# A change to a kernel

A Trainium2 kernel in raw Bass. Each change is traced through the code before it is run; then its result is given, and at the end why.

## The inputs

From the reference program:

~~~python
D_MODEL = 1024
BATCH = 1
SEQ = 512
DEPTH = 2
DEC_BATCH = 1
DEC_SEQ = 64
PAST_LEN = 128
CHUNK = 64
N_META = 16
N_AB = (DEPTH + 1) // 2
N_POOL = DEPTH // 2
A_HEADS = 4
A_DK = 128
A_DV = 128
A_KW = A_HEADS * A_DK
A_VW = A_HEADS * A_DV
B_HEADS = 4
B_DH = 128
B_QW = B_HEADS * B_DH
IDX_HEADS = 4
IDX_DIM = 64
TOPK_MAX = 256
Q_BLOCK = 128
MIX_W = A_VW + B_QW
IN_SPLITS = (A_KW, A_KW, A_VW, A_VW, B_QW, B_DH, B_DH, IDX_HEADS * IDX_DIM, IDX_DIM, IDX_HEADS)
IN_COLS = sum(IN_SPLITS)
ROPE_THETA = 500000.0
ROT_FRAC = 4
POOL_WINDOWS = (2, 4, 8, 16)
POOL_GROUP = D_MODEL // len(POOL_WINDOWS)
POOL_HIST = max(POOL_WINDOWS) - 1
D_FF = 2816
RMS_EPS = 1e-6
NEG_BIG = -1e30
kernel_name = 'hybrid_streaming_hgrn2_dsa_pool_step'
_drawn_inputs = setup_inputs
def setup_inputs(seed: int = 0) -> dict:
    key = jax.random.key(seed)
    ks = jax.random.split(key, 25)
    f32 = jnp.float32
    def nrm(k, shape, scale=1.0):
        return jax.random.normal(k, shape, f32) * scale
    def gain(k, shape):
        return 1.0 + 0.05 * jax.random.normal(k, shape, f32)
    return {
        'x_prompt': nrm(ks[0], (BATCH, SEQ, D_MODEL)),
        'x_sample': nrm(ks[1], (DEC_BATCH, DEC_SEQ, D_MODEL)),
        'cache_k': nrm(ks[2], (N_AB, DEC_BATCH, PAST_LEN, B_DH)),
        'cache_v': nrm(ks[3], (N_AB, DEC_BATCH, PAST_LEN, B_DH)),
        'cache_ki': nrm(ks[4], (N_AB, DEC_BATCH, PAST_LEN, IDX_DIM)),
        'state_hgrn': nrm(ks[5], (N_AB, DEC_BATCH, A_HEADS, A_DK, A_DV), 0.5),
        'state_pool': nrm(ks[6], (N_POOL, DEC_BATCH, POOL_HIST, D_MODEL)),
        'meta_tokens': nrm(ks[7], (N_META, D_MODEL)),
        'norm_ffn1': gain(ks[8], (DEPTH, D_MODEL)),
        'ffn1_wg': nrm(ks[9], (DEPTH, D_MODEL, D_FF), D_MODEL ** -0.5),
        'ffn1_wu': nrm(ks[10], (DEPTH, D_MODEL, D_FF), D_MODEL ** -0.5),
        'ffn1_wd': nrm(ks[11], (DEPTH, D_FF, D_MODEL), D_FF ** -0.5),
        'norm_mix': gain(ks[12], (DEPTH, D_MODEL)),
        'norm_ffn2': gain(ks[13], (DEPTH, D_MODEL)),
        'ffn2_wg': nrm(ks[14], (DEPTH, D_MODEL, D_FF), D_MODEL ** -0.5),
        'ffn2_wu': nrm(ks[15], (DEPTH, D_MODEL, D_FF), D_MODEL ** -0.5),
        'ffn2_wd': nrm(ks[16], (DEPTH, D_FF, D_MODEL), D_FF ** -0.5),
        'ab_w_in': nrm(ks[17], (N_AB, D_MODEL, IN_COLS), D_MODEL ** -0.5),
        'ab_w_out': nrm(ks[18], (N_AB, MIX_W, D_MODEL), MIX_W ** -0.5),
        'hgrn_lb_logits': nrm(ks[19], (N_AB, A_KW), 0.5),
        'hgrn_out_norm': gain(ks[20], (N_AB, A_VW)),
        'attn_q_norm': gain(ks[21], (N_AB, B_DH)),
        'attn_k_norm': gain(ks[22], (N_AB, B_DH)),
        'pool_w': nrm(ks[23], (N_POOL, len(POOL_WINDOWS), POOL_GROUP, POOL_GROUP), POOL_GROUP ** -0.5),
        'pool_scale': gain(ks[24], (N_POOL, D_MODEL)),
    }
def setup_inputs(seed=0):
    import zlib
    import numpy as np
    out = dict(_drawn_inputs(seed))
    spreads = {}
    factors = {'state_hgrn': 6.342,
     'hgrn_out_norm': 3.187,
     'attn_q_norm': 8.0,
     'norm_ffn2': 3.29,
     'pool_scale': 4.641}
    for name, (base, spread) in spreads.items():
        noise = np.random.default_rng([zlib.crc32(name.encode()), seed]).standard_normal(out[name].shape)
        drawn = base * np.exp(spread * noise) if base else spread * noise
        out[name] = __import__('jax').numpy.asarray(drawn.astype(out[name].dtype))
    for name, factor in factors.items():
        out[name] = (out[name] * factor).astype(out[name].dtype)
    return out
~~~

## The kernel

This version passes the check below. Parts that the changes do not touch are left out, as marked.

~~~python
from contextlib import ExitStack
import numpy as np
# ... lines 3 to 8 stand in the diff
D_MODEL, D_FF = 1024, 2816
SEQ, N_META, N_SAMPLE, PAST = 512, 16, 64, 128
N_PROMPT = SEQ + N_META
MAIN = 512
TAIL = N_PROMPT - MAIN
NT = N_PROMPT + N_SAMPLE
HALF = NT // 2
SMP0, TAIL0 = MAIN, MAIN + N_SAMPLE
DC = D_MODEL // P
FC = D_FF // P
HEADS, DH = 4, 128
IDX_HEADS, IDX_DIM = 4, 64
# ... lines 21 to 26 left out
ROPE_THETA = 500000.0
POOL_WINDOWS = (2, 4, 8, 16)
POOL_HIST = 15
# ... lines 30 to 36 stand in the diff
WIDTH = [144, 272, 400, 528, 528]
LEVELS = [64, 32, 16, 8, 4, 2, 1]
# ... lines 39 to 42 left out
FFN_OF_STAGE = {0: 0, 2: 1, 3: 2, 5: 3}
UNIT0 = {0: 0, 1: FFN_UNITS, 2: FFN_UNITS + IN_UNITS + OUT_UNITS}
UNIT0[3] = UNIT0[2] + FFN_UNITS
UNIT0[5] = UNIT0[3] + FFN_UNITS
def build(nc, d):
    with ExitStack() as ctx:
        def sb(name, shape, dt=F32):
            return ctx.enter_context(nc.sbuf_tensor(name, shape, dt))
        def sem(name):
# ... lines 52 to 58 stand in the diff
        rnorm = sb("rnorm", [P, NT])
        act_out = sb("act_out", [P, 2, NT])
        ones = sb("ones", [P, P])
        ident = sb("ident", [P, P])
        eps = sb("eps", [P, 1])
# ... lines 64 to 70 stand in the diff
            assert top[0] <= ARENA, top[0]
            return arena[:, top[0] - n:top[0]]
# ... lines 73 to 131 left out
        ps = ctx.enter_context(nc.psum_tensor("ps", [P, 8, 512], F32))
        psf = ps[:, :, :].rearrange("p b n -> p (b n)")
        def state(i):
# ... lines 135 to 142 stand in the diff
        resid_done = sem("resid_done")
        square_done = sem("square_done")
        sumsq_zero = sem("sumsq_zero")
        sumsq_done = sem("sumsq_done")
        sumall_done = sem("sumall_done")
        root_done = sem("root_done")
        rnorm_done = sem("rnorm_done")
        normed_done = sem("normed_done")
        dve_step = sem("dve_step")
        act_step = sem("act_step")
        pool_step = sem("pool_step")
        names = """vw_in ai_in ab_in rope_in state_in vw_mm vw_evac ai_mm ai_evac raw_evac perm_mm rope_done
# ... lines 155 to 159 left out
            pool_in hist_zero ue_done pwin_done pool_mm out_sem y_out kperm_mm qperm_done ao_free""".split()
        s = {n: sem(n) for n in names}
# ... lines 162 to 184 stand in the diff
            sync.wait_ge(s["y_out"], 16 * DC)
        @block.gpsimd
        def _(pool):
            g = nc.gpsimd
            def link(ins):
                nonlocal_step[0] += 1
                ins.then_inc(pool_step, 1)
                pool.wait_ge(pool_step, nonlocal_step[0])
            nonlocal_step = [0]
            pool.dma_start(ident[:], d["ident"]).then_inc(consts_in, 16)
            pool.dma_start(mask_bits[:], d["masks"]).then_inc(consts_in, 16)
# ... lines 196 to 201 stand in the diff
            pool.dma_start(ropes, d["rope_idx"]).then_inc(s["rope_in"], 16)
# ... lines 203 to 205 left out
            pool.dma_start(d["v"][:, 0:4], vb[:, 0:4]).then_inc(s["out_sem"], 16)
            pool.dma_start(d["v"][0:ROWS[4], 4], vb[0:ROWS[4], 4]).then_inc(s["out_sem"], 16)
            pool.wait_ge(s["rope_done"], 3)
            pool.dma_start(ropes, d["rope_head"]).then_inc(s["rope_in"], 16)
            pool.dma_start(d["ki"], kit[0:IDX_DIM]).then_inc(s["out_sem"], 16)
            pool.wait_ge(s["gate_l1"], 1)
            link(g.tensor_scalar(gate_b, zf, 0.0, None, ALU.min))
            g.tensor_tensor(gate_b, gate_b, gate_a, ALU.subtract).then_inc(s["gate_min"], 1)
            pool.wait_ge(s["gate_min"], 1)
            g.tensor_tensor(ka, gate_b, zf, ALU.subtract).then_inc(s["gate_min"], 1)
# ... lines 216 to 222 left out
            g.tensor_tensor(zf, gate_a, gate_b, ALU.add).then_inc(s["gate_logf"], 1)
# ... lines 224 to 227 left out
            for n, (kind, hp, h) in enumerate(DECAYS):
# ... lines 229 to 240 left out
                elif kind == "k":
                    for lo, w in ((0, P), (SMP0, N_SAMPLE), (TAIL0, TAIL)):
# ... lines 243 to 245 left out
                        last = g.tensor_tensor(ev, bv[:, :, :, w - 1:w].to_broadcast([P, 2, cols // w, w]), bv,
                                               ALU.subtract)
                    last.then_inc(s["diff_done"], 1)
            pool.wait_ge(s["rope_done"], 4)
            pool.dma_start(d["k"], kt).then_inc(s["out_sem"], 16)
            pool.wait_ge(s["state_done"], 5)
# ... lines 252 to 257 stand in the diff
            pool.dma_start(ue[:, :, N_PROMPT + POOL_HIST:PS0], d["state_pool"]).then_inc(s["pool_in"], 16)
            g.memset(ue[:, :, 0:POOL_HIST], 0.0).then_inc(s["hist_zero"], 1)
# ... lines 260 to 265 stand in the diff
            a = nc.scalar
            steps = [0]
            def link(ins):
                steps[0] += 1
                ins.then_inc(act_step, 1)
                act.wait_ge(act_step, steps[0])
            def halves(bank):
                return ps[:, bank:bank + 2, 0:HALF]
            def split(ap):
                return ap.rearrange("p (b n) -> p b n", b=2)
            def root_of(stage):
# ... lines 277 to 300 stand in the diff
                    act.wait_ge(sumsq_done, c - 1)
                a.activation(square[:, c % 2, :], resid[:, c, :], ACT.Square).then_inc(square_done, 1)
            root_of(0)
            ffn(0)
            U = UNIT0[1] + 2
# ... lines 306 to 313 left out
            for n, dst in enumerate((kit, qit[:, 0], qit[:, 1])):
                act.wait_ge(unit_done, U + n + 1)
                a.activation(split(dst), halves(2 * (n % 2)), ACT.Copy).then_inc(s["raw_evac"], 1)
            for t in range(TILES):
                act.wait_ge(s["ai_mm"], t + 1)
                a.activation(va[0:ROWS[t], t], ps[0:ROWS[t], 4 + t % 2, :], ACT.Copy).then_inc(s["ai_evac"], 1)
            n = 0
            for t in range(TILES):
                for h in range(IDX_HEADS):
# ... lines 323 to 325 left out
                    bank = 4 + 2 * (n % 2)
                    a.activation(relu_sc[0:ROWS[t], n % 2, 0:WIDTH[t]],
                                 psf[0:ROWS[t], bank * 512:bank * 512 + WIDTH[t]], ACT.Relu,
                                 scale=IDX_DIM ** -0.5).then_inc(s["relu_done"], 1)
                    n += 1
            act.wait_ge(unit_done, U + 3 + 1)
            a.activation(split(kt), halves(2), ACT.Copy).then_inc(s["raw_evac"], 1)
            a.activation(split(square[:, 0, :]), halves(2), ACT.Square).then_inc(s["qk_sq"], 1)
# ... lines 334 to 354 left out
            a.activation(rqs[:, 0:4], ps[:, 4, 0:16].rearrange("p (t h) -> p t h", t=4), ACT.Sqrt, bias=eps[:, 0:1],
                         scale=1.0 / DH)
            a.activation(rqs[0:ROWS[4], 4], ps[0:ROWS[4], 4, 16:20], ACT.Sqrt, bias=eps[0:ROWS[4], 0:1],
                         scale=1.0 / DH).then_inc(s["qroot_done"], 1)
# ... lines 359 to 405 left out
            for h in range(HEADS):
                if h >= 2:
                    act.wait_ge(s["osum_mm"], h - 1)
                a.activation(square[:, h % 2, :], zf[:, h], ACT.Square).then_inc(s["osq_done"], 1)
# ... lines 410 to 417 left out
            for t in range(TILES):
# ... lines 419 to 424 left out
                for c, (kw, kc, parts) in enumerate(key_chunks(t)):
# ... lines 426 to 428 left out
                    for lo, n in parts:
                        last = a.activation(probs_t[0:kw, c, :, lo:lo + n],
                                            ps[0:kw, 4 + ev % 2, :].rearrange("p (h n) -> p h n", h=HEADS)[:, :, lo:lo + n],
                                            ACT.Copy)
                    last.then_inc(s["pt_evac"], 1)
                    ev += 1
                act.wait_ge(s["pv_mm"], t + 1)
# ... lines 436 to 451 stand in the diff
            def halves(bank):
                return ps[:, bank:bank + 2, 0:HALF]
            def split(ap):
                return ap.rearrange("p (b n) -> p b n", b=2)
            def norm(stage, write=None):
                dve.wait_ge(root_done, stage + 1)
# ... lines 458 to 496 stand in the diff
                if c:
# ... lines 498 to 503 stand in the diff
            link(v.reciprocal(lb_shift, lb_e))
            link(v.tensor_tensor(lb_e, lb_e, lb_shift, ALU.mult))
            link(v.tensor_tensor(lb, lb_e, lb_e, ALU.subtract))
            link(v.tensor_scalar(lb_free, lb, -1.0, 1.0, ALU.mult, ALU.add))
# ... lines 508 to 515 stand in the diff
                v.tensor_tensor(x, x, act_out[:, 0, :], ALU.add).then_inc(s["rope_done"], 1)
            dve.wait_ge(s["rope_in"], 16)
# ... lines 518 to 521 left out
            for t in range(TILES):
                r, w = ROWS[t], WIDTH[t]
                for h in range(IDX_HEADS):
                    dve.wait_ge(s["relu_done"], n + 1)
                    if h == 0:
                        if t == 0:
                            dve.wait_ge(s["vw_evac"], TILES)
                        ins = v.tensor_scalar(score[0:r, t, 0:w], relu_sc[0:r, n % 2, 0:w], wi[0:r, t, 0:1], None,
                                              ALU.mult)
                    else:
                        ins = v.scalar_tensor_tensor(score[0:r, t, 0:w], relu_sc[0:r, n % 2, 0:w],
                                                     wi[0:r, t, h:h + 1], score[0:r, t, 0:w], ALU.mult, ALU.add)
                    ins.then_inc(s["isc_acc"], 1)
# ... lines 535 to 624 left out
            dve.wait_ge(s["out_sem"], 16 * 4)
            for i in range(6):
                dve.wait_ge(s["delta_mm"], i + 1)
                src = states_hi[:, 2] if i == 5 else state(max(i - 1, 0))
# ... lines 629 to 640 left out
            for h in range(HEADS):
# ... lines 642 to 644 left out
                v.tensor_tensor(normed[:, h, :], zf[:, h], rnorm[:], ALU.mult).then_inc(s["oa_done"], 1)
                dve.wait_ge(s["oa_done"], h + 1)
            for t in range(TILES):
                r, w = ROWS[t], WIDTH[t]
                for h in range(HEADS):
# ... lines 650 to 652 left out
                    bank = 2 * (h % 2)
# ... lines 654 to 656 left out
                    v.tensor_scalar(nbias[0:r, h:h + 1], mx[0:r, h:h + 1], rq[0:r, t, h:h + 1], -1.0, ALU.mult,
                                    ALU.mult).then_inc(s["masked_done"], 1)
                    dve.wait_ge(s["masked_done"], t * HEADS + h + 1)
                for h in range(HEADS):
                    dve.wait_ge(s["exp_done"], t * HEADS + h + 1)
# ... lines 662 to 671 stand in the diff
                if c == 0:
                    dve.wait_ge(unit_done, UNIT0[3] + FFN_UNITS + 2)
                    dve.wait_ge(resid_done, 2 + DC * 4)
                for lo, n, dst in ((0, MAIN, PP0), (TAIL0, TAIL, PP0 + MAIN), (SMP0, N_SAMPLE, PS0)):
                    v.scalar_tensor_tensor(ue[:, c, dst:dst + n], resid[:, c, lo:lo + n], gains[:, 4, c:c + 1],
                                           rnorm[:, lo:lo + n], ALU.mult, ALU.mult).then_inc(s["ue_done"], 1)
# ... lines 678 to 682 left out
            for gi, w in enumerate(POOL_WINDOWS):
                cs = slice(2 * gi, 2 * gi + 2)
                src, step, k = ue[:, cs], 1, 0
                while step < w:
# ... lines 687 to 689 left out
                    src, step, k = dst, 2 * step, k + 1
                dst = bufs[k % 2][:, cs]
                link(v.tensor_tensor(dst[:, :, PP0:PP0 + 16], src[:, :, PP0:PP0 + 16],
                                     inv_cnt[:, gi:gi + 1, :].to_broadcast([P, 2, 16]), ALU.mult))
                link(v.tensor_scalar(dst[:, :, PP0 + 16:UE], src[:, :, PP0 + 16:UE], 1.0 / w, None, ALU.mult))
                for lo, n, at in ((0, MAIN, PP0), (TAIL0, TAIL, PP0 + MAIN), (SMP0, N_SAMPLE, PS0)):
# ... lines 696 to 701 stand in the diff
                r = split(resid[:, c, :])
                v.scalar_tensor_tensor(r, halves(4 * (c % 2)), pscale[:, c:c + 1], r, ALU.mult, ALU.add) \
                    .then_inc(resid_done, 1)
                if c % 2:
                    for b in range(2):
                        add_squares(DC * 5, c - 1, b)
            norm(5)
            dve.wait_ge(s["out_sem"], 16 * 8)
            ffn(5, last=True)
        @block.tensor
        def _(pe):
            mm = nc.tensor.matmul
            def arrived(unit, b, i=0):
                pe.wait_ge(weights_in[b], 16 * (i + unit // 2 + 1))
            def sum_squares(stage):
                pe.wait_ge(sumsq_done, DC * (stage + 1))
                for hf in range(2):
                    last = mm(ps[:, 2 + hf, 0:HALF], ones[:], square_sum[:, hf * HALF:(hf + 1) * HALF], start=True,
                              stop=True)
                last.then_inc(sumall_done, 1)
            def product(bank, w, x, k, n):
                for hf in range(2):
# ... lines 724 to 753 stand in the diff
            mm(ps[:, 7, 0:2], ones[:], ones[:, 0:2], start=True, stop=True).then_inc(unit_done, 2)
            sum_squares(0)
            ffn(0)
            U = UNIT0[1]
            x = normed
            def cols(t):
                return slice(t * P, t * P + ROWS[t])
            pe.wait_ge(normed_done, 2 * DC)
# ... lines 762 to 769 left out
            def in_unit(n):
# ... lines 771 to 776 left out
                last.then_inc(unit_done, 1)
# ... lines 778 to 804 left out
            for t in range(TILES):
                for h in range(IDX_HEADS):
                    if n >= 2:
                        pe.wait_ge(s["relu_done"], n - 1)
                    bank = 4 + 2 * (n % 2)
# ... lines 810 to 920 left out
            for t in range(TILES):
                r = ROWS[t]
                for h in range(HEADS):
# ... lines 924 to 928 left out
                    bank = 2 * (h % 2)
# ... lines 930 to 995 left out
NORMED = {0: 0, 1: 1, 2: 2, 3: 3, 5: 4}
# ... lines 997 to 1004 left out
        last = mm(ps[0:ROWS[t], 4, 4 * t + h:4 * t + h + 1], square[:, (h + 1) % 2, t * P:t * P + ROWS[t]],
                  ones[:, 0:1], start=True, stop=True)
# ... lines 1007 to 1009 left out
def rope_tables(dim, heads_in_chunk):
    half = dim // 8
    inv = (np.float32(ROPE_THETA) ** (-np.arange(half, dtype=np.float32) / np.float32(half))).astype(np.float32)
# ... lines 1013 to 1025 left out
    return table.astype(np.float32), np.eye(P, dtype=np.float32)[perm]
def shape_constants():
# ... lines 1028 to 1030 left out
    src, dst = i[:, None], i[None, :]
# ... lines 1032 to 1049 left out
def kernel(**inputs):
# ... lines 1051 to 1057 left out
    w_in = i["ab_w_in"][0]
    c = np.cumsum((0, 512, 512, 512, 512, 512, 128, 128, 256, 64, 4))
    aq, af, ai, ag, bq, bk, bv, bqi, bki, bw = (w_in[:, c[n]:c[n + 1]] for n in range(10))
    gains = np.stack([i["norm_ffn1"][0], i["norm_mix"][0], i["norm_ffn2"][0],
# ... lines 1062 to 1105 left out
~~~

## The check

Each version is built for the chip and then run in the instruction-level simulator with its race detector on. The run must end, and the outputs must be finite and agree with the reference within bounds. A version can fail by a data race, a semaphore race, a deadlock, NaN or inf, wrong values, a read of memory that it has not written, or a refusal by the build. The simulator fills memory that was never written with NaN and refuses most reads of bytes that still belong to an earlier tile.

## Change 1, to the kernel above

~~~diff
--- before.py
+++ after.py
@@ -3,6 +3,10 @@
 import concourse.bass as bass
 from concourse import mybir
 F32 = mybir.dt.float32
+F16 = mybir.dt.float16
+U32 = mybir.dt.uint32
+AXIS_X = mybir.AxisListType.X
+ALL_MAX = bass.bass_isa.ReduceOp.max
 ACT = mybir.ActivationFunctionType
 ALU = mybir.AluOpType
 P = 128
@@ -30,7 +34,10 @@
 FFN_UNITS = FC + DC
 IN_UNITS = 20
 OUT_UNITS = DC
-WSLOT = FC * P
+UP_W, DN_W = 2 * DC * P, FC * P
+WSLOT = DN_W
+EXPONENT = 0x7F800000
+TINY = 2.0 ** -100
 VW = DH + IDX_HEADS
 TILES = 5
 ROWS = [P, P, P, P, N_SAMPLE + TAIL]
@@ -52,7 +59,16 @@
             return ctx.enter_context(nc.semaphore(name))
         resid = sb("resid", [P, DC, NT])
         normed = sb("normed", [P, DC, NT])
+        normed16 = normed[:, :, :].rearrange("p c n -> p (c n)").bitcast(F16) \
+            .rearrange("p (a c n) -> p a c n", a=2, c=DC)
         wslot = sb("wslot", [P, 2, WSLOT])
+        scales = sb("scales", [P, 160])
+        gmax, gall, gexp, inv_x = (scales[:, 6 * i:6 * i + 6] for i in range(4))
+        gains16 = scales[:, 24:72].rearrange("p (s c) -> p s c", s=6)
+        wmax, wall, wexp, wdown, wscale, wback = (scales[:, 72 + 2 * i:74 + 2 * i] for i in range(6))
+        hmax = scales[:, 84:84 + FC]
+        hmax1, hall, hexp, hdown, hscale, inv_h = (scales[:, 106 + i:107 + i] for i in range(6))
+        gscale = scales[:, 112:118]
         square = sb("square", [P, 2, NT])
         square_sum = sb("square_sum", [P, NT])
         root = sb("root", [P, NT])
@@ -64,7 +80,10 @@
         gains = sb("gains", [P, 6, DC])
         ARENA = 31900
         arena = sb("arena", [P, ARENA])
-        hidden = arena[:, 0:FC * NT].rearrange("p (f n) -> p f n", f=FC)
+        HN = FC * NT
+        hidden16 = arena[:, 0:HN].bitcast(F16).rearrange("p (a f n) -> p a f n", a=2, f=FC)
+        hidden = arena[:, HN:2 * HN].rearrange("p (f n) -> p f n", f=FC)
+        w16 = arena[:, 2 * HN:2 * HN + 2 * WSLOT].bitcast(F16).rearrange("p (b a n) -> p b a n", b=2, a=2)
         top = [0]
         def take(n):
             top[0] += n
@@ -135,8 +154,20 @@
             return states_lo[:, i] if i < 3 else states_hi[:, i - 3]
         consts_in = sem("consts_in")
         resid_in = sem("resid_in")
+        gains_in = sem("gains_in")
         weights_in = [sem("weights_in0"), sem("weights_in1")]
         unit_done = sem("unit_done")
+        gmax_done, gall_done, gscale_done = sem("gmax_done"), sem("gall_done"), sem("gscale_done")
+        wmax_done = sem("wmax_done")
+        wall_done = sem("wall_done")
+        wexp_done, wdown_done = sem("wexp_done"), sem("wdown_done")
+        wscale_done = sem("wscale_done")
+        wback_done = sem("wback_done")
+        whigh_done = sem("whigh_done")
+        wlow_done = sem("wlow_done")
+        hmax_done, hall_done, hscale_done = sem("hmax_done"), sem("hall_done"), sem("hscale_done")
+        hhigh_done, hlow_done = sem("hhigh_done"), sem("hlow_done")
+        scaled_done, nhigh_done = sem("scaled_done"), sem("nhigh_done")
         ones_set = sem("ones_set")
         hid_done = sem("hid_done")
         silu_done = sem("silu_done")
@@ -162,23 +193,36 @@
         block = ctx.enter_context(nc.Block())
         @block.sync
         def _(sync):
+            sync.dma_start(gains[:], d["gains"]).then_inc(gains_in, 16)
             sync.dma_start(resid[:], d["x"]).then_inc(resid_in, 16)
-            sync.dma_start(gains[:], d["gains"]).then_inc(resid_in, 16)
-            def load_units(src, unit0, n, width):
-                with sync.Fori(0, n // 2) as i:
+            def load(src, u, b, width):
+                sync.dma_start(wslot[:, b, 0:width], src[bass.ds(u, 1)].rearrange("u p n -> (u p) n")) \
+                    .then_inc(weights_in[b], 16)
+            def load_units(src, unit0, n, width, first=0):
+                with sync.Fori(first // 2, n // 2) as i:
                     for b in range(2):
                         sync.wait_ge(unit_done, 2 * i + unit0 + b + 1)
-                        sync.dma_start(wslot[:, b, 0:width], src[bass.ds(2 * i + b, 1)].rearrange("u p n -> (u p) n")) \
-                            .then_inc(weights_in[b], 16)
-            def load_ffn(f, stage):
-                load_units(d["w_up"][f], UNIT0[stage], FC, 2 * DC * P)
-                load_units(d["w_dn"][f], UNIT0[stage] + FC, DC, FC * P)
-            load_ffn(0, 0)
-            load_units(d["w_in"], UNIT0[1], IN_UNITS, DC * P)
+                        load(src, 2 * i + b, b, width)
+            def load_split(src, ffn_unit0, n, width, first=0):
+                with sync.Fori(first // 2, n // 2) as i:
+                    for b in range(2):
+                        sync.wait_ge(wlow_done, 2 * i + ffn_unit0 + b + 1)
+                        load(src, 2 * i + b, b, width)
+            def load_ffn(f, first=0):
+                load_split(d["w_up"][f], f * FFN_UNITS, FC, 2 * DC * P, first)
+                load_split(d["w_dn"][f], f * FFN_UNITS + FC, DC, FC * P)
+            load_ffn(0)
+            for b in range(2):
+                sync.wait_ge(wlow_done, FFN_UNITS + b + 1)
+                load(d["w_in"], b, b, DC * P)
+            load_units(d["w_in"], UNIT0[1], IN_UNITS, DC * P, first=2)
             load_units(d["w_out"], UNIT0[1] + IN_UNITS, OUT_UNITS, DC * P)
-            load_ffn(1, 2)
-            load_ffn(2, 3)
-            load_ffn(3, 5)
+            for b in range(2):
+                sync.wait_ge(unit_done, UNIT0[2] + b + 1)
+                load(d["w_up"][1], b, b, 2 * DC * P)
+            load_ffn(1, first=2)
+            load_ffn(2)
+            load_ffn(3)
             with sync.Fori(0, DC) as i:
                 sync.wait_ge(resid_done, i + 2 + 5 * DC + 1)
                 sync.dma_start(d["y"][:, bass.ds(i, 1), :], resid[:, bass.ds(i, 1), :]).then_inc(s["y_out"], 16)
@@ -196,6 +240,29 @@
             pool.dma_start(smalls[:, 40:44], d["lb_logits"]).then_inc(consts_in, 16)
             pool.dma_start(cgain, d["cgain"]).then_inc(consts_in, 16)
             pool.dma_start(pscale, d["pool_scale"]).then_inc(consts_in, 16)
+            def all_max(n, done):
+                b = done
+                pool.wait_ge(wmax_done, n + 1)
+                pool.wait_ge(gmax_done, 1)
+                g.partition_all_reduce(wall[:, b:b + 1], wmax[:, b:b + 1], P, ALL_MAX).then_inc(wall_done, 1)
+            def ffn(f, ahead):
+                n0 = f * FFN_UNITS
+                with pool.Fori(0, FC // 2) as i:
+                    for b in range(2):
+                        all_max(2 * i + n0 + 2 + b, b)
+                pool.wait_ge(hmax_done, f + 1)
+                g.partition_all_reduce(hall, hmax1, P, ALL_MAX).then_inc(hall_done, 1)
+                with pool.Fori(0, (DC - 2 + 2 * ahead) // 2) as i:
+                    for b in range(2):
+                        all_max(2 * i + n0 + FC + 2 + b, b)
+            def first_two(f):
+                for b in range(2):
+                    all_max(f * FFN_UNITS + b, b)
+            pool.wait_ge(gmax_done, 1)
+            g.partition_all_reduce(gall, gmax, P, ALL_MAX).then_inc(gall_done, 1)
+            first_two(0)
+            ffn(0, 0)
+            pool.wait_ge(unit_done, FFN_UNITS + 2)
             pool.dma_start(adm, d["adm"]).then_inc(consts_in, 16)
             pool.dma_start(cache, d["cache"]).then_inc(consts_in, 16)
             pool.dma_start(perms, d["perms"]).then_inc(consts_in, 16)
@@ -252,6 +319,9 @@
             pool.dma_start(d["hgrn_p"], states_hi[:, 1]).then_inc(s["out_sem"], 16)
             pool.wait_ge(s["sample_state"], 1)
             pool.dma_start(d["hgrn_s"], states_hi[:, 3]).then_inc(s["out_sem"], 16)
+            first_two(1)
+            ffn(1, 1)
+            ffn(2, 0)
             pool.wait_ge(unit_done, UNIT0[3] + FFN_UNITS + 2)
             pool.dma_start(w_pool, d["w_pool"]).then_inc(s["pool_in"], 16)
             pool.dma_start(inv_cnt, d["inv_cnt"]).then_inc(s["pool_in"], 16)
@@ -260,6 +330,8 @@
             pool.wait_ge(s["ue_done"], 3 * DC)
             pool.dma_start(d["pool_p"], ue[:, :, N_PROMPT:N_PROMPT + POOL_HIST]).then_inc(s["out_sem"], 16)
             pool.dma_start(d["pool_s"], ue[:, :, UE - POOL_HIST:UE]).then_inc(s["out_sem"], 16)
+            first_two(3)
+            ffn(3, 0)
             pool.wait_ge(s["out_sem"], 16 * 8)
         @block.scalar
         def _(act):
@@ -277,24 +349,62 @@
                 act.wait_ge(sumall_done, stage + 1)
                 a.activation(split(root[:]), halves(2), ACT.Sqrt, bias=eps[:, 0:1], scale=1.0 / D_MODEL) \
                     .then_inc(root_done, 1)
-            def squares_in_down(stage):
+            def square_chunk(stage, c, b):
+                act.wait_ge(resid_done, c + 2 + DC * stage + 1)
+                act.wait_ge(sumsq_done, c + DC * (stage + 1) - 1)
+                a.activation(square[:, b, :], resid[:, bass.ds(c, 1), :].rearrange("p a n -> p (a n)"),
+                             ACT.Square).then_inc(square_done, 1)
+            def squares(stage):
                 with act.Fori(0, DC // 2) as i:
                     for b in range(2):
-                        act.wait_ge(resid_done, 2 * i + b + 2 + DC * stage + 1)
-                        act.wait_ge(sumsq_done, 2 * i + b + DC * (stage + 1) - 1)
-                        a.activation(square[:, b, :], resid[:, bass.ds(2 * i + b, 1), :].rearrange("p a n -> p (a n)"),
-                                     ACT.Square).then_inc(square_done, 1)
+                        square_chunk(stage, 2 * i + b, b)
                 root_of(stage + 1)
-            def ffn(stage, last=False):
+            def weight_high(stage, u, b, width):
+                act.wait_ge(wscale_done, u + FFN_OF_STAGE[stage] * FFN_UNITS + 1)
+                act.wait_ge(unit_done, u + UNIT0[stage] + 1)
+                a.activation(w16[:, b, 0, 0:width], wslot[:, b, 0:width], ACT.Copy, scale=wscale[:, b:b + 1]) \
+                    .then_inc(whigh_done, 1)
+            def silu(stage, u, b):
                 f = FFN_OF_STAGE[stage]
-                with act.Fori(0, FC // 2) as i:
+                act.wait_ge(unit_done, u + UNIT0[stage] + 2 + 1)
+                act.wait_ge(hid_done, u + FC * f + 1)
+                act.wait_ge(wback_done, u + f * FFN_UNITS + 1)
+                a.activation(split(act_out[:, b, :]), halves(4 * b), ACT.Silu, scale=wback[:, b:b + 1]) \
+                    .then_inc(silu_done, 1)
+            def normed_high(f):
+                for c in range(DC):
+                    act.wait_ge(scaled_done, DC * f + c + 1)
+                    a.activation(normed16[:, 0, c, :], square[:, c % 2, :], ACT.Copy).then_inc(nhigh_done, 1)
+            def ffn(stage, next_stage=None, last=False):
+                f = FFN_OF_STAGE[stage]
+                normed_high(f)
+                weight_high(stage, 1, 1, UP_W)
+                with act.Fori(0, FC // 2 - 1) as i:
                     for b in range(2):
-                        act.wait_ge(unit_done, 2 * i + b + UNIT0[stage] + 2 + 1)
-                        act.wait_ge(hid_done, 2 * i + b + FC * f + 1)
-                        a.activation(split(act_out[:, b, :]), halves(4 * b), ACT.Silu).then_inc(silu_done, 1)
+                        silu(stage, 2 * i + b, b)
+                        weight_high(stage, 2 * i + b + 2, b, UP_W)
+                silu(stage, FC - 2, 0)
+                weight_high(stage, FC, 0, DN_W)
+                silu(stage, FC - 1, 1)
+                act.wait_ge(hscale_done, f + 1)
+                with act.Fori(0, FC) as i:
+                    a.activation(hidden16[:, 0, bass.ds(i, 1), :].rearrange("p a n -> p (a n)"),
+                                 hidden[:, bass.ds(i, 1), :].rearrange("p a n -> p (a n)"), ACT.Copy,
+                                 scale=hscale).then_inc(hhigh_done, 1)
+                weight_high(stage, FC + 1, 1, DN_W)
+                with act.Fori(0, DC // 2 - 1) as i:
+                    for b in range(2):
+                        weight_high(stage, 2 * i + b + FC + 2, b, DN_W)
+                        if not last:
+                            square_chunk(stage, 2 * i + b, b)
+                if next_stage:
+                    weight_high(next_stage, 0, 0, UP_W)
                 if not last:
-                    squares_in_down(stage)
-            act.wait_ge(resid_in, 32)
+                    for c in range(DC - 2, DC):
+                        square_chunk(stage, c, c % 2)
+                    root_of(stage + 1)
+            weight_high(0, 0, 0, UP_W)
+            act.wait_ge(resid_in, 16)
             act.wait_ge(ones_set, 3)
             for c in range(DC):
                 if c >= 2:
@@ -436,16 +546,18 @@
                 a.activation(normed[:, 4:8, t * P:t * P + r],
                              ps[:, 6 + t % 2, :].rearrange("p (h n) -> p h n", h=HEADS)[:, :, 0:r], ACT.Copy) \
                     .then_inc(s["pv_evac"], 1)
-            squares_in_down(1)
-            ffn(2)
+            weight_high(2, 0, 0, UP_W)
+            squares(1)
+            ffn(2, next_stage=3)
             ffn(3)
-            squares_in_down(4)
+            weight_high(5, 0, 0, UP_W)
+            squares(4)
             ffn(5, last=True)
         @block.vector
         def _(dve):
             v = nc.vector
             steps = [0]
-            def link(ins):
+            def link(ins, wait_for_last=False):
                 steps[0] += 1
                 ins.then_inc(dve_step, 1)
                 dve.wait_ge(dve_step, steps[0])
@@ -458,39 +570,164 @@
                 v.reciprocal(rnorm[:], root[:]).then_inc(rnorm_done, 1)
                 dve.wait_ge(rnorm_done, stage + 1)
                 v.memset(square_sum[:], 0.0).then_inc(sumsq_zero, 1)
+                if stage in FFN_OF_STAGE:
+                    f = FFN_OF_STAGE[stage]
+                    for c in range(DC + 1):
+                        if 2 <= c < DC:
+                            dve.wait_ge(normed_done, DC * NORMED[stage] + c - 1)
+                        if c < DC:
+                            v.scalar_tensor_tensor(square[:, c % 2, :], resid[:, c, :], gains16[:, stage, c:c + 1],
+                                                   rnorm[:], ALU.mult, ALU.mult).then_inc(scaled_done, 1)
+                        if c:
+                            dve.wait_ge(scaled_done, DC * f + c)
+                            dve.wait_ge(nhigh_done, DC * f + c)
+                            v.tensor_tensor(normed16[:, 1, c - 1, :], square[:, (c - 1) % 2, :],
+                                            normed16[:, 0, c - 1, :], ALU.subtract).then_inc(normed_done, 1)
+                    return
                 for c in range(DC):
                     if write:
                         write(c)
                     else:
                         v.scalar_tensor_tensor(normed[:, c, :], resid[:, c, :], gains[:, stage, c:c + 1], rnorm[:],
                                                ALU.mult, ALU.mult).then_inc(normed_done, 1)
+            def add_one(base, c, b):
+                dve.wait_ge(square_done, c + base + 1)
+                dve.wait_ge(sumsq_done, c + base)
+                v.tensor_tensor(square_sum[:], square_sum[:], square[:, b, :], ALU.add).then_inc(sumsq_done, 1)
             def add_squares(base, i, b):
-                dve.wait_ge(square_done, i + b + base + 1)
-                dve.wait_ge(sumsq_done, i + b + base)
-                v.tensor_tensor(square_sum[:], square_sum[:], square[:, b, :], ALU.add).then_inc(sumsq_done, 1)
-            def update_residual(stage, unit0, factor, last=False):
+                add_one(base, i + b, b)
+            def update_chunk(stage, unit, c, b, factor):
+                dve.wait_ge(unit_done, unit + 2 + 1)
+                r = split(resid[:, bass.ds(c, 1), :].rearrange("p a n -> p (a n)"))
+                v.scalar_tensor_tensor(r, halves(4 * b), factor, r, ALU.mult, ALU.add).then_inc(resid_done, 1)
+            def update_residual(stage, unit0, factor):
                 dve.wait_ge(sumsq_zero, stage + 1)
                 with dve.Fori(0, DC // 2) as i:
                     for b in range(2):
-                        dve.wait_ge(unit_done, 2 * i + b + unit0 + 2 + 1)
-                        r = split(resid[:, bass.ds(2 * i + b, 1), :].rearrange("p a n -> p (a n)"))
-                        v.scalar_tensor_tensor(r, halves(4 * b), factor, r, ALU.mult, ALU.add).then_inc(resid_done, 1)
-                    if not last:
-                        for b in range(2):
-                            add_squares(DC * (stage + 1), 2 * i, b)
-            def ffn(stage, last=False):
+                        update_chunk(stage, 2 * i + b + unit0, 2 * i + b, b, factor)
+                    for b in range(2):
+                        add_squares(DC * (stage + 1), 2 * i, b)
+            def weight_max(stage, u, b, width):
+                n = u + UNIT0[stage]
+                slot_loads = (n - b) // 2 if isinstance(n, int) else None
+                dve.wait_ge(weights_in[b], 16 * (slot_loads + 1) if slot_loads is not None else n * 8 + 16 - 8 * b)
+                v.tensor_reduce(wmax[:, b:b + 1], wslot[:, b, 0:width], AXIS_X, ALU.max, apply_absolute_value=True) \
+                    .then_inc(wmax_done, 1)
+            def weight_scale(stage, u, b):
+                n = u + FFN_OF_STAGE[stage] * FFN_UNITS + 1
+                dve.wait_ge(wall_done, n)
+                v.tensor_scalar(wexp[:, b:b + 1].bitcast(U32), wall[:, b:b + 1].bitcast(U32), EXPONENT, None,
+                                ALU.bitwise_and).then_inc(wexp_done, 1)
+                dve.wait_ge(wexp_done, n)
+                v.tensor_scalar(wdown[:, b:b + 1], wexp[:, b:b + 1], 2.0 ** -13, TINY, ALU.mult, ALU.max) \
+                    .then_inc(wdown_done, 1)
+                dve.wait_ge(wdown_done, n)
+                v.reciprocal(wscale[:, b:b + 1], wdown[:, b:b + 1]).then_inc(wscale_done, 1)
+            def weight_back(stage, u, b, inv):
+                v.tensor_scalar(wback[:, b:b + 1], wdown[:, b:b + 1], inv, None, ALU.mult).then_inc(wback_done, 1)
+            def weight_low(stage, u, b, width):
+                dve.wait_ge(whigh_done, u + FFN_OF_STAGE[stage] * FFN_UNITS + 1)
+                v.scalar_tensor_tensor(w16[:, b, 1, 0:width], wslot[:, b, 0:width], wscale[:, b:b + 1],
+                                       w16[:, b, 0, 0:width], ALU.mult, ALU.subtract).then_inc(wlow_done, 1)
+            def first_unit(stage):
+                weight_max(stage, 0, 0, UP_W)
+                weight_scale(stage, 0, 0)
+                weight_back(stage, 0, 0, inv_x[:, stage:stage + 1])
+                weight_low(stage, 0, 0, UP_W)
+                weight_max(stage, 1, 1, UP_W)
+            def hidden_chunk(stage, u, b):
                 f = FFN_OF_STAGE[stage]
-                with dve.Fori(0, FC // 2) as i:
-                    for b in range(2):
-                        dve.wait_ge(silu_done, 2 * i + b + FC * f + 1)
-                        v.tensor_tensor(split(hidden[:, bass.ds(2 * i + b, 1), :].rearrange("p a n -> p (a n)")),
-                                        split(act_out[:, b, :]), halves(4 * b + 2), ALU.mult).then_inc(hid_done, 1)
-                update_residual(stage, UNIT0[stage] + FC, 0.5, last)
+                dve.wait_ge(silu_done, u + FC * f + 1)
+                dve.wait_ge(wback_done, u + f * FFN_UNITS + 1)
+                h = hidden[:, bass.ds(u, 1), :].rearrange("p a n -> p (a n)")
+                v.scalar_tensor_tensor(split(h), halves(4 * b + 2), wback[:, b:b + 1], split(act_out[:, b, :]),
+                                       ALU.mult, ALU.mult).then_inc(hid_done, 1)
+                dve.wait_ge(hid_done, u + FC * f + 2 + 1)
+                v.tensor_reduce(hmax[:, bass.ds(u, 1)], h, AXIS_X, ALU.max, apply_absolute_value=True)
+            def ffn(stage, next_stage=None, last=False):
+                f = FFN_OF_STAGE[stage]
+                ix = inv_x[:, stage:stage + 1]
+                weight_scale(stage, 1, 1)
+                weight_back(stage, 1, 1, ix)
+                weight_low(stage, 1, 1, UP_W)
+                weight_max(stage, 2, 0, UP_W)
+                def up_turn(u, b, next_w, after_w):
+                    weight_scale(stage, u + 1, 1 - b)
+                    hidden_chunk(stage, u - 1, 1 - b)
+                    if next_w == UP_W:
+                        weight_back(stage, u + 1, 1 - b, ix)
+                    weight_low(stage, u + 1, 1 - b, next_w)
+                    weight_max(stage, u + 2, b, after_w)
+                with dve.Fori(0, FC // 2 - 2) as i:
+                    up_turn(2 * i + 1, 1, UP_W, UP_W)
+                    up_turn(2 * i + 2, 0, UP_W, UP_W)
+                up_turn(FC - 3, 1, UP_W, UP_W)
+                up_turn(FC - 2, 0, UP_W, DN_W)
+                up_turn(FC - 1, 1, DN_W, DN_W)
+                hidden_chunk(stage, FC - 1, 1)
+                link(v.tensor_reduce(hmax1, hmax, AXIS_X, ALU.max), wait_for_last=True)
+                v.tensor_copy(hexp, hmax1).then_inc(hmax_done, 1)
+                dve.wait_ge(hall_done, f + 1)
+                link(v.tensor_scalar(hexp.bitcast(U32), hall.bitcast(U32), EXPONENT, None, ALU.bitwise_and))
+                link(v.tensor_scalar(hdown, hexp, 2.0 ** -13, TINY, ALU.mult, ALU.max))
+                v.reciprocal(hscale, hdown).then_inc(hscale_done, 1)
+                link(v.tensor_scalar(inv_h, hdown, 0.5, None, ALU.mult))
+                weight_back(stage, FC, 0, inv_h)
+                dve.wait_ge(hscale_done, f + 1)
+                with dve.Fori(0, FC) as i:
+                    dve.wait_ge(hhigh_done, i + FC * f + 1)
+                    v.scalar_tensor_tensor(hidden16[:, 1, bass.ds(i, 1), :].rearrange("p a n -> p (a n)"),
+                                           hidden[:, bass.ds(i, 1), :].rearrange("p a n -> p (a n)"), hscale,
+                                           hidden16[:, 0, bass.ds(i, 1), :].rearrange("p a n -> p (a n)"),
+                                           ALU.mult, ALU.subtract).then_inc(hlow_done, 1)
+                dve.wait_ge(sumsq_zero, stage + 1)
+                def down_turn(u, c, b, back=True, split_next=True, after=None, add=True):
+                    if split_next:
+                        weight_scale(stage, u + 1, 1 - b)
+                    if c is not None:
+                        dve.wait_ge(wback_done, u - 1 + f * FFN_UNITS + 1)
+                        update_chunk(stage, u - 1 + UNIT0[stage], c, 1 - b, wback[:, 1 - b:2 - b])
+                    if split_next:
+                        weight_back(stage, u + 1, 1 - b, inv_h)
+                        weight_low(stage, u + 1, 1 - b, DN_W)
+                    if after:
+                        weight_max(stage, u + 2, b, after)
+                    if add and not last:
+                        add_one(DC * (stage + 1), c - 1, b)
+                down_turn(FC, None, 0, after=DN_W, add=False)
+                down_turn(FC + 1, 0, 1, after=DN_W, add=False)
+                with dve.Fori(0, DC // 2 - 2) as i:
+                    down_turn(2 * i + FC + 2, 2 * i + 1, 0, after=DN_W)
+                    down_turn(2 * i + FC + 3, 2 * i + 2, 1, after=DN_W)
+                down_turn(FFN_UNITS - 2, DC - 3, 0)
+                if next_stage:
+                    weight_max(next_stage, 0, 0, UP_W)
+                    weight_scale(next_stage, 0, 0)
+                down_turn(FFN_UNITS - 1, DC - 2, 1, split_next=False)
+                if next_stage:
+                    weight_back(next_stage, 0, 0, inv_x[:, next_stage:next_stage + 1])
+                    weight_low(next_stage, 0, 0, UP_W)
+                    weight_max(next_stage, 1, 1, UP_W)
+                dve.wait_ge(wback_done, FFN_UNITS * (f + 1))
+                update_chunk(stage, UNIT0[stage] + FFN_UNITS - 1, DC - 1, 1, wback[:, 1:2])
+                if not last:
+                    for c in range(DC - 2, DC):
+                        add_one(DC * (stage + 1), c, c % 2)
             v.memset(ones[:], 1.0).then_inc(ones_set, 1)
             v.memset(eps[:], RMS_EPS).then_inc(ones_set, 1)
             v.memset(square_sum[:], 0.0).then_inc(ones_set, 1)
             v.memset(act_out[:, 0, 0:1], 0.0).then_inc(hid_done, 2)
             v.memset(act_out[:, 0, 1:2], 0.0).then_inc(resid_done, 2)
+            v.memset(act_out[:, 0, 2:3], 0.0).then_inc(wlow_done, 2)
+            dve.wait_ge(gains_in, 16)
+            v.tensor_reduce(gmax, gains[:], AXIS_X, ALU.max, apply_absolute_value=True).then_inc(gmax_done, 1)
+            dve.wait_ge(gall_done, 1)
+            link(v.tensor_scalar(gexp.bitcast(U32), gall.bitcast(U32), EXPONENT, None, ALU.bitwise_and))
+            link(v.tensor_scalar(inv_x, gexp, 2.0 ** -9, TINY, ALU.mult, ALU.max))
+            link(v.reciprocal(gscale, inv_x))
+            link(v.tensor_tensor(gains16, gains[:], gscale.rearrange("p (s a) -> p s a", a=1).to_broadcast([P, 6, DC]),
+                                 ALU.mult))
+            first_unit(0)
             dve.wait_ge(ones_set, 3)
             for c in range(DC):
                 dve.wait_ge(square_done, c + 1)
@@ -498,6 +735,8 @@
                     dve.wait_ge(sumsq_done, c)
                 v.tensor_tensor(square_sum[:], square_sum[:], square[:, c % 2, :], ALU.add).then_inc(sumsq_done, 1)
             norm(0)
+            ffn(0)
+            norm(1)
             dve.wait_ge(consts_in, 16 * 8)
             link(v.tensor_tensor(lb_e, lb_in, lb_in, ALU.subtract))
             link(v.tensor_scalar(lb_e, lb_e, 1.0, None, ALU.add))
@@ -508,8 +747,6 @@
             link(v.tensor_scalar(lb_on, lb, 0.0, None, ALU.is_gt))
             link(v.tensor_scalar(lb_e, lb_on, -1.0, 1.0, ALU.mult, ALU.add))
             v.tensor_tensor(lb_shift, lb, lb_e, ALU.add).then_inc(s["lb_done"], 1)
-            ffn(0)
-            norm(1)
             def rope(x, table, bank):
                 link(v.tensor_tensor(x, x, ropes[:, 0], ALU.mult))
                 link(v.tensor_tensor(split(act_out[:, 0, :]), halves(bank), split(ropes[:, 1]), ALU.mult))
@@ -662,10 +899,11 @@
                     link(v.reciprocal(pinv[0:r, h:h + 1], psumv[0:r, h:h + 1]))
                     v.tensor_scalar(probs[0:r, h, 0:w], probs[0:r, h, 0:w], pinv[0:r, h:h + 1], None, ALU.mult) \
                         .then_inc(s["p_done"], 1)
+            dve.wait_ge(s["out_sem"], 16 * 6)
+            first_unit(2)
             update_residual(1, UNIT0[1] + IN_UNITS, 1.0)
             norm(2)
-            dve.wait_ge(s["out_sem"], 16 * 6)
-            ffn(2)
+            ffn(2, next_stage=3)
             norm(3)
             ffn(3)
             def to_ue(c):
@@ -696,6 +934,7 @@
                     last = v.tensor_tensor(pooled[:, cs, lo:lo + n], dst[:, :, at:at + n], ue[:, cs, at:at + n],
                                            ALU.subtract)
                 last.then_inc(s["pwin_done"], 1)
+            first_unit(5)
             dve.wait_ge(sumsq_zero, 5)
             for c in range(DC):
                 dve.wait_ge(s["pool_mm"], c + 1)
@@ -724,30 +963,43 @@
                     last = mm(ps[:, bank + hf, 0:HALF], w, x[:, hf * HALF:(hf + 1) * HALF], start=(k == 0),
                               stop=(k == n - 1))
                 return last
+            def product16(bank, w_high, w_low, x_high, x_low, k, n):
+                for w, x, first, final in ((w_high, x_high, True, False), (w_high, x_low, False, False),
+                                           (w_low, x_high, False, True)):
+                    for hf in range(2):
+                        last = mm(ps[:, bank + hf, 0:HALF], w, x[:, hf * HALF:(hf + 1) * HALF],
+                                  start=(first and k == 0), stop=(final and k == n - 1))
+                return last
             def ffn(stage, last_stage=False):
                 f = FFN_OF_STAGE[stage]
+                n0 = f * FFN_UNITS
                 with pe.Fori(0, FC // 2) as i:
                     for b in range(2):
-                        arrived(UNIT0[stage], b, i)
+                        pe.wait_ge(wlow_done, 2 * i + b + n0 + 2 + 1)
                         pe.wait_ge(hid_done, 2 * i + b + FC * f + 1)
-                        w = wslot[:, b, 0:2 * DC * P].rearrange("p (g c n) -> p g c n", g=2, c=DC)
+                        w = w16[:, b, :, 0:UP_W].rearrange("p a (g c n) -> p a g c n", g=2, c=DC)
                         for c in range(DC):
                             if b == 0:
                                 pe.wait_ge(normed_done, DC * NORMED[stage] + c + 1)
                             for gu in range(2):
-                                last = product(4 * b + 2 * gu, w[:, gu, c, :], normed[:, c, :], c, DC)
+                                last = product16(4 * b + 2 * gu, w[:, 0, gu, c, :], w[:, 1, gu, c, :],
+                                                 normed16[:, 0, c, :], normed16[:, 1, c, :], c, DC)
                         last.then_inc(unit_done, 1)
-                with pe.Fori(0, DC // 2) as i:
+                def down(i, b, follow):
+                    pe.wait_ge(wlow_done, 2 * i + b + n0 + FC + 2 + 1)
+                    pe.wait_ge(resid_done, 2 * i + b + DC * stage + 1)
+                    w = w16[:, b, :, 0:DN_W].rearrange("p a (c n) -> p a c n", c=FC)
+                    for c in range(FC):
+                        if follow:
+                            pe.wait_ge(hlow_done, FC * f + c + 1)
+                        last = product16(4 * b, w[:, 0, c, :], w[:, 1, c, :], hidden16[:, 0, c, :],
+                                         hidden16[:, 1, c, :], c, FC)
+                    last.then_inc(unit_done, 1)
+                down(0, 0, True)
+                down(0, 1, False)
+                with pe.Fori(1, DC // 2) as i:
                     for b in range(2):
-                        arrived(UNIT0[stage] + FC, b, i)
-                        pe.wait_ge(resid_done, 2 * i + b + DC * stage + 1)
-                        pe.wait_ge(hid_done, 2 + FC * f + FC - 1 + b)
-                        w = wslot[:, b, :].rearrange("p (c n) -> p c n", c=FC)
-                        for c in range(FC):
-                            if c == FC - 1 and b == 0:
-                                pe.wait_ge(hid_done, 2 + FC * f + c + 1)
-                            last = product(4 * b, w[:, c, :], hidden[:, c, :], c, FC)
-                        last.then_inc(unit_done, 1)
+                        down(i, b, False)
                 if not last_stage:
                     sum_squares(stage + 1)
             pe.wait_ge(ones_set, 3)
~~~

### Trace

1. Hunks in order.
 - Constants: F16, U32, widths UP_W=2048, DN_W=2816.
 - Tiles: `scales` [P,160], `normed16` as a view of `normed`; the arena is recut into `hidden16`, `hidden`, `w16`.
 - New semaphores for max, scale, high and low steps.
 - Sync: loads are gated by `wlow_done`, with special first pairs.
 - Pool: all-reduces of `wmax` and `hmax1`; adm, cache and perms loads come later.
 - ACT: `weight_high`, `normed_high`, `silu` with scale, hidden high halves.
 - DVE: `link` gains `wait_for_last`; norm splits into halves; new weight and hidden steps; `first_unit(0/2/5)`; the lb block moves.
 - PE: three-pass `product16`, new waits.

2. Space. HN = 22*592 = 13024; 2*HN + 2*2816 = 31680, below ARENA = 31900. `hidden16` holds 2*22*592 halves in HN words, and `w16` holds 4*2816 halves in 5632 words. `scales` uses columns 0 to 117 of 160. Unit bases are 0, 30, 58, 88, 118, all even, so slot parity holds.

3. Does a `weights_in` wait accept the wrong load? `16 * (slot_loads + 1)` gives 16 for n=0 and 16*30 for n=58; the loop form `n * 8 + 16 - 8 * b` gives 32 for n=3, b=1. Slot b receives one load per unit of its parity, and the next load waits until its predecessor has been consumed. The counts are exact.

4. Up loop, first trips. `wlow_done` starts at 2. Unit 0's low half makes it 3, which releases PE's `n0 + 2 + 1` and sync's load of unit 2. DVE in `up_turn(1,1)` scales unit 2, runs `hidden_chunk(0)`, then waits for `whigh_done` 3. ACT reaches `weight_high(2)` after `silu(0)`, which needs `unit_done` 3 and `wback_done` 1; both are available. Middle and last trips repeat this: `up_turn(21)` scales unit 22, whose maximum came from `up_turn(20)`. Pool's 22 calls cover units 2 to 23, matching the order of `weight_max`. No cycle here.

5. Are small scale columns overwritten early? `wmax[b]` is rewritten after `wall_done` for the former unit; `wscale[b]` after that unit's `whigh_done`; `wback[b]` after `silu_done` and the hidden multiply's own `hid_done` wait. Each rewrite has its wait.

6. The hidden maxima. `hidden_chunk` waits `hid_done` at u+3 and issues `v.tensor_reduce(hmax[:, bass.ds(u, 1)], h, AXIS_X, ALU.max, apply_absolute_value=True)`. This has no `.then_inc`. For columns 0 to 20, later DVE instructions are waited on before the final reduction, for example `hid_done` 24 in chunk 21, and DVE's queue is FIFO. Column 21 has no such follower.

7. The neighbours after chunk 21 are `hidden_chunk(stage, FC - 1, 1)` and then `link(v.tensor_reduce(hmax1, hmax, AXIS_X, ALU.max), wait_for_last=True)`. Does the flag place a wait between them? The body of `link` still increments `steps`, attaches `then_inc` and waits for that instruction; it never consults `wait_for_last`. The argument instruction is also already issued when `link` begins, so its wait stands after the read. Nothing lies between the writer of column 21 and the reader of columns 0 to 21.

8. Does same-engine order suffice? The Trainium skill's Vector engine page says the DRAIN does not make a same-engine read-after-write safe and that AWS's compiler treats one as needing a semaphore. The surrounding code waits on its own increments, as with `rnorm_done` after the reciprocal. So `hmax` column 21 is written and read with nothing ordering the two, on every schedule, first in `ffn(0)`.

9. Hidden and down phases of stage 0. `tensor_copy(hexp, hmax1)` releases Pool, and `hall_done` returns. ACT's 22 `hhigh_done` increments meet DVE's waits, then `weight_high(23)` feeds `down_turn(22)`. PE's first down unit needs `wlow_done` 25 = 2+23, reached with unit 22. Update 0 follows in `down_turn(23)`. ACT squares chunk 0 after `resid_done` 3, and `add_one` takes `square_done` 9. Pool's loop of 3 trips covers units 24 to 29. No hang here.

10. Crossing to stage 2. DVE now runs `first_unit(2)` before `update_residual(1, ...)`. Its `weight_max` needs unit 58 in slot 0. Sync loads that only after `unit_done` reaches `UNIT0[2] + 0 + 1` = 59; with the initial 2, that means unit 56, output unit 6, is finished. `update_residual` reads `halves(4*b)`, two bank pairs alternately, so output unit 2 and later reuse pairs DVE must have read. Those reads stand behind `first_unit(2)`. PE's output-unit waits are in left-out lines; with any proper guard on bank reuse, PE waits for DVE, DVE for the load, and sync for PE.

11. Do the other two preloads share that fault? `first_unit(0)` needs `wlow_done` 1 and 2, supplied by the memset of 2. `first_unit(5)` needs load gates of 91 and 92, reached by the 90 low halves already made plus 2. ACT's `weight_high(5,0)` then waits for `unit_done` 119, available once PE finished stage 3. Neither closes a cycle.

12. Normalization split. For c=2, DVE waits `normed_done` 1 before reusing `square[:,0,:]`; ACT's high copy waits `scaled_done`, and DVE's subtraction waits `nhigh_done`. These accesses close.

13. Weighing. The unordered `hmax` pair occurs in `ffn(0)`, is visible in printed lines and holds on every schedule. The stage 2 wait cycle is met much later and rests partly on left-out PE lines. The forecast is a data race reported at the final `hmax` reduction, with the hang as the next candidate.

Verdict before the run: it fails with a data race (chance of passing: 4 in 100).

### Result

The version failed with a data race.

~~~text
RaceCondition: Single-core race (core 0)
READ(scales) without proper synchronization with prior op WRITE(scales) which is DVE instruction #219, but this READ is only synchronized with DVE instructions through #218.
Prior Instruction I-1911 : DVE TensorReduce wait:S[hid_done]>=24 out=[dt.float32@scales_set+105:[[160, 128], [1, 1]]] in=[dt.float32@arena_set+25456:[[31900, 128], [1, 592]]] op=AluOpType.max axis=AxisListType.X apply_absolute_value=True 
Current Instruction I-1912 : DVE TensorReduce out=[dt.float32@scales_set+106:[[160, 128], [1, 1]]] in=[dt.float32@scales_set+84:[[160, 128], [1, 22]]] op=AluOpType.max axis=AxisListType.X  update:S[dve_step]++1
~~~

## Trying a fix

Steps 6 to 8 found this: the read of `scales_set+84`, 22 wide, is `hmax`; the write at +105 is column 21, instruction #219, synchronized only through #218. A wait on #219 is needed. Step 10's cycle is also mended: `first_unit(2)` precedes the residual update in DVE, `weight_high(2, ...)` precedes `squares(1)` in ACT.

~~~diff
--- before.py
+++ after.py
@@ -547,6 +547,6 @@
                              ps[:, 6 + t % 2, :].rearrange("p (h n) -> p h n", h=HEADS)[:, :, 0:r], ACT.Copy) \
                     .then_inc(s["pv_evac"], 1)
+            squares(1)
             weight_high(2, 0, 0, UP_W)
-            squares(1)
             ffn(2, next_stage=3)
             ffn(3)
@@ -644,5 +644,5 @@
                                        ALU.mult, ALU.mult).then_inc(hid_done, 1)
                 dve.wait_ge(hid_done, u + FC * f + 2 + 1)
-                v.tensor_reduce(hmax[:, bass.ds(u, 1)], h, AXIS_X, ALU.max, apply_absolute_value=True)
+                return v.tensor_reduce(hmax[:, bass.ds(u, 1)], h, AXIS_X, ALU.max, apply_absolute_value=True)
             def ffn(stage, next_stage=None, last=False):
                 f = FFN_OF_STAGE[stage]
@@ -665,5 +665,5 @@
                 up_turn(FC - 2, 0, UP_W, DN_W)
                 up_turn(FC - 1, 1, DN_W, DN_W)
-                hidden_chunk(stage, FC - 1, 1)
+                link(hidden_chunk(stage, FC - 1, 1))
                 link(v.tensor_reduce(hmax1, hmax, AXIS_X, ALU.max), wait_for_last=True)
                 v.tensor_copy(hexp, hmax1).then_inc(hmax_done, 1)
@@ -900,7 +900,7 @@
                     v.tensor_scalar(probs[0:r, h, 0:w], probs[0:r, h, 0:w], pinv[0:r, h:h + 1], None, ALU.mult) \
                         .then_inc(s["p_done"], 1)
+            update_residual(1, UNIT0[1] + IN_UNITS, 1.0)
             dve.wait_ge(s["out_sem"], 16 * 6)
             first_unit(2)
-            update_residual(1, UNIT0[1] + IN_UNITS, 1.0)
             norm(2)
             ffn(2, next_stage=3)
~~~

`link` now increments `dve_step` on the last column's reduction and waits before `hmax1` reads it; it sits outside the Fori loops, so the count stays static. In stage 2 the residual updates free the banks and ACT supplies their squares before both engines turn to unit 58, whose load gate is then met; `out_sem` still guards the arena. The remaining risk is a further race in the new arena layout or the left-out lines. Chance of passing: 72 in 100.

The patched version failed with a data race.

~~~text
RaceCondition: Single-core race (core 0)
WRITE(scales) without proper synchronization with prior op READ(scales) which is DVE instruction #258, but this WRITE is only synchronized with DVE instructions through #256.
Prior Instruction I-1973 : DVE TensorScalarPtr wait:S[unit_done]>=25 out=[dt.float32@resid_set:[[4736, 128], [1, 592]]] in=[dt.float32@ps_set:[[4096, 128], [512, 2], [1, 296]], dt.float32@scales_set+82:[[160, 128], [1, 1]], dt.float32@resid_set:[[4736, 128], [1, 592]]] op0=AluOpType.mult reverse0=False op1=AluOpType.add reverse1=False apply_transpose=False is_tensor_scalar_addr=False is_scalar_tensor_tensor=True is_tensor_tensor_scan=False negate_second_output=False  update:S[resid_done]++1
[cut]
~~~

### A second try, on top of the first

The `hmax` race is gone; the first patch fell short of a fault that it hid. The prior read at `scales_set+82` is `wback` column 0, since `wback` starts at 72 + 10. DVE #258 is the update of chunk 0 in `down_turn(FC + 1, 0, 1, ...)`, waiting `unit_done` 25. The current instruction is cut; the next write of that column is `weight_back(stage, u + 1, 1 - b, inv_h)`. `weight_scale` waits `wdown_done`, which covers the `wdown` write, #256; the reciprocal is #257, then the update #258, with no wait after it. The change added that `weight_back` after `update_chunk`. The update's own `resid_done` increment must be awaited before the rewrite. Placed inside `down_turn` after `update_chunk`, the wait also covers the `next_stage` rewrite after the last turn, which has the same slip.

~~~diff
--- before.py
+++ after.py
@@ -688,4 +688,5 @@
                         dve.wait_ge(wback_done, u - 1 + f * FFN_UNITS + 1)
                         update_chunk(stage, u - 1 + UNIT0[stage], c, 1 - b, wback[:, 1 - b:2 - b])
+                        dve.wait_ge(resid_done, c + 2 + DC * stage + 1)
                     if split_next:
                         weight_back(stage, u + 1, 1 - b, inv_h)
~~~

`resid_done` starts each stage at 2 + DC * stage, so chunk c brings exactly the awaited count, 3 for the reported update. The instruction awaited is already issued, so no cycle arises. `hidden_chunk` already waits `hid_done` before its column is rewritten, and the `wdown_done` wait covers the older uses of `wscale`. The last update precedes a norm that follows it through ACT and PE. What remains is likely in the arena overlap of the later stages. Chance of passing: 72 in 100.

The patched version passed the check.

The run confirms that the reported races are gone with all edits together; no hunk was tested alone, and the version was not run on a chip. The patch cures both. The second race was hidden by the first run's stop, not by the first patch. The stage 2 reorder puts `first_unit(2)` behind the output updates. In stages 0, 3 and 5, where `next_stage` is not given, the last turn's `resid_done` wait guards no rewrite that follows in the same `ffn`. "A wait on #219 is needed" is too narrow: a later VectorE compute instruction's increment would do. The unused `wait_for_last` flag could go.

## Why change 1 failed

The deciding rule comes from the first message, and the Trainium skill's VectorE page agrees: the DRAIN does not make a same-engine read-after-write safe. Before the change there was no `hmax`, and `wback` did not exist; the residual update took the constant 0.5, so neither hazard could arise.

The second fault is a write after a read on the same queue. By the second message the check asks for a wait there too: the write has to be ordered after the reading instruction, and waits on earlier ones do not cover it.

A chip is exposed to the first fault: that page measured stale reads of the previous operation's tail with no semaphore. Here `hmax1` could miss chunk 21 and use an old or unset value, so the hidden scale could be wrong; how far the outputs would move was not measured.

The trace in hindsight. Steps 6 to 8 decided it: a last reduction without an increment, a flag never consulted, and a read directly behind it.

Step 5 is false in "Each rewrite has its wait": in `down_turn`, `update_chunk` reads `wback[:, 1 - b:2 - b]` and `weight_back` rewrites that column with no wait between. The second run reported this race, and the patched version adds the `resid_done` wait.

Step 10's cycle rests partly on left-out PE lines and on "any proper guard". The patched version does not have it, since `update_residual(1, ...)` now precedes `first_unit(2)` and `squares(1)` precedes `weight_high(2, ...)`. The hang is likely, but no run showed it: both failing runs stopped in the first FFN.

To carry over. When a helper gains a flag that promises a wait, read its body. For a reduction over columns written by a loop on the same VectorE queue, check that a wait before the read covers the last column's writer. When a small column is reused, check each rewrite against its last reader in every phase, on the same engine too.
